# A change to a kernel

A Trainium2 kernel in raw Bass. Each change is traced through the code before it is run; then its result is given, and at the end why.

## The inputs

From the reference program:

~~~python
D_MODEL = 1024
BATCH = 1
SEQ = 512
DEPTH = 2
HEAD_DIM = 64
NSA_Q_HEADS = 6
NSA_KV_HEADS = 2
NSA_HPG = NSA_Q_HEADS // NSA_KV_HEADS
NSA_WIDTH = NSA_Q_HEADS * HEAD_DIM
N_BRANCH = 3
NSA_KV_COLS = N_BRANCH * 2 * NSA_KV_HEADS * HEAD_DIM
CMP_BLOCK = 32
CMP_STRIDE = 16
CMP_HIDDEN = 64
SEL_BLOCK = 64
SEL_TOP_N = 16
WINDOW = 512
FORCE_SCORE = 1.0e4
GLA_HEADS = 6
GLA_DK = 32
GLA_DV = 64
GLA_WIDTH = GLA_HEADS * GLA_DV
GLA_GATE_RANK = 16
GLA_GATE_NORM = 16.0
GLA_CHUNK = 64
POOL_WINDOWS = (2, 4, 8, 16)
POOL_GROUPS = 4
POOL_GROUP = 64
POOL_WIDTH = POOL_GROUPS * POOL_GROUP
MIX_WIDTH = NSA_WIDTH + GLA_WIDTH + POOL_WIDTH
SPLIT_SIZES = (NSA_WIDTH, NSA_KV_COLS, NSA_Q_HEADS * N_BRANCH,
               GLA_HEADS * GLA_DK, GLA_HEADS * GLA_DK, GLA_WIDTH, GLA_GATE_RANK, GLA_WIDTH,
               POOL_WIDTH)
P_IN = sum(SPLIT_SIZES)
D_FF = 4 * D_MODEL
ROPE_THETA = 500000.0
ROPE_DIM = HEAD_DIM // 4
Q_BLOCK = 128
SEL_Q_BLOCK = 32
LN_EPS = 1e-5
NA_QC = 16
def setup_inputs(seed=0):
    out = dict(first_inputs(seed))
    for name, value in second_inputs(seed + 1).items():
        if name != "x":
            out[name + "_2"] = value
    return out
def setup_inputs(seed=0):
    import zlib
    import numpy as np
    out = dict(_drawn_inputs(seed))
    spreads = {}
    factors = {'cmp_pos': 8.815,
     'gla_w_gate2': 2.931,
     'gla_b_gate': 8.0,
     'gla_norm_g': 22.282,
     'pool_scale': 25.904,
     'b_sink_2': 8.0}
    for name, (base, spread) in spreads.items():
        noise = np.random.default_rng([zlib.crc32(name.encode()), seed]).standard_normal(out[name].shape)
        drawn = base * np.exp(spread * noise) if base else spread * noise
        out[name] = __import__('jax').numpy.asarray(drawn.astype(out[name].dtype))
    for name, factor in factors.items():
        out[name] = (out[name] * factor).astype(out[name].dtype)
    return out
~~~

## The kernel

This version passes the check below. Parts that the changes do not touch are left out, as marked.

~~~python
from contextlib import ExitStack, contextmanager
import numpy as np
import concourse.bass as bass
from concourse import mybir
F32 = mybir.dt.float32
F32R = mybir.dt.float32r
ALU = mybir.AluOpType
ACT = mybir.ActivationFunctionType
AX = mybir.AxisListType
P = 128
S = 512
D = 1024
DC = D // P
QT = S // P
# ... lines 15 to 19 left out
HD = 64
N_CMP = 31
# ... lines 22 to 24 left out
N_PROJ = 21
# ... lines 26 to 40 left out
A_TILES, A_QK, A_PART, A_NEED = 9, 6, 3, 36
B_TILES, B_PART = ("k0", "v0", "q0", "q1", "k1", "q2", "q3", "v1", "q4", "q5", "q6", "q7"), 4
# ... lines 43 to 47 left out
N_PART = 6
PART_ORDER = [(m, j) for j in range(N_PART) for m in range(2)] + [(m, j) for m in range(2, DC) for j in range(N_PART)]
# ... lines 50 to 53 left out
PLACED = {
# ... lines 55 to 64 left out
    132: [("read_norm", 2)], 135: [("read_out", 2)], 138: [("pools", 0)], 144: [("scores", 0)],
    147: [("values_in", 0)], 149: [("exps", (0, i)) for i in range(5)], 150: [("scores", 1)], 153: [("norm", 0)],
# ... lines 67 to 88 left out
BY_ONE, BY_TWO, BY_THREE, GATED = together(1), together(2), together(3, 2), together(3, 4)
# ... lines 90 to 100 left out
def woven(n_tiles, part, turned, order, parts=None):
    at, due = 0, []
    n = yield
    while True:
        out_ = []
        for _ in range(n):
            if at < n_tiles * 8 + 8 * part:
                out_.append(("dense", at))
# ... lines 109 to 111 left out
                if at <= n_tiles * 8:
                    m, kc = order[at - 1] if at <= len(order) else divmod(at - 1, 8)
                    if kc == 7:
                        out_.append(("unit", m))
                        if turned(m):
# ... lines 117 to 125 left out
def plan_n(order):
    dense = woven(N_PROJ, N_PART, lambda d: False, order, PART_ORDER)
    next(dense)
    at = moved = passed = 0
    def take(n):
# ... lines 131 to 140 left out
        for _ in range(n):
# ... lines 142 to 146 left out
            yield from dense.send(1)
            at += 1
            yield from PLACED.get(at, ())
# ... lines 150 to 152 left out
    yield from take(156)
    for s in range(12):
        t = s % QT
        parts = [("exps", (s + 1, i)) for i in range(5 if t == 3 else 4)] if s < 11 else []
        groups = [(s, i) for i in range(t + 1)] + ([(s, QT)] if t == 0 else [])
        if s == 9:
            parts = parts[1:]
        if s == 9:
            yield from take(1)
        for n, g in enumerate(groups):
            if n:
                yield from take(1)
            yield "blocks", g
            if n == 0 and t == 0 and s:
                yield "out_lo", s // QT - 1
            if s in (2, 10):
                yield from (parts[:0], parts[:2], parts[2:])[n]
            else:
                yield from parts[len(parts) * n // len(groups):len(parts) * (n + 1) // len(groups)]
        if s < 11:
            yield "norm", s + 1
        if s < 10:
            yield "scores", s + 2
        yield from take((4, 3, 3 if s == 10 else 2, 4 if s < 11 else 1)[t])
        yield "values", s
        if s == 8:
            yield "exps", (10, 0)
# ... lines 180 to 184 left out
    yield from take(1)
    yield "out_lo", 2
    yield from take(99)
    yield "lower", DC - 1
def plan_a():
    dense = woven(4 * A_TILES, A_PART, lambda d: d % A_TILES >= A_QK, BY_THREE)
    next(dense)
    yield from dense.send(62)
    yield "scores", 0
    yield from dense.send(4)
    yield "exps", 0
    yield from dense.send(6)
    yield "norm", 0
    yield from dense.send(4)
    for s in range(16):
        n = (6, 6, 6) if s < 11 else (5, 5, 4) if s == 11 else (2, 2, 2)
        if s < 15:
            yield "scores", s + 1
        yield "blocks", (s, 0)
        if s % 4 == 0 and s:
            yield "out_lo", s // 4 - 1
        yield from dense.send(n[0])
        yield "blocks", (s, 1)
        if s < 15:
            yield "exps", s + 1
        yield from dense.send(n[1])
        yield "blocks", (s, 2)
        if s < 15:
            yield "norm", s + 1
        yield from dense.send(n[2])
        yield "values", s
        if s % 4 == 3:
            yield "out", s // 4
    yield from dense.send(99)
    yield "out_lo", 3
def plan_b():
    dense = woven(len(B_TILES), B_PART, lambda d: B_TILES[d][0] == "v", BY_THREE)
    next(dense)
    yield from dense.send(40)
    yield "scores", 0
    yield "exps", 0
    yield from dense.send(3)
# ... lines 227 to 256 stand in the diff
    return range(max(s % QT - 1, 0), min(s % QT + 2, QT))
class Count:
    def __init__(self, eng):
        self.eng, self.n, self.loops, self.homes = eng, {}, [], []
# ... lines 261 to 265 left out
    def at(self, name, back=0, div=1, mult=1):
        v = (self.n.get(name, 0) // div - back) * mult
        for i, per in self.loops:
            k = per.get(name, 0) // div * mult
            if k:
                v = i * k + v
        return v
# ... lines 273 to 301 left out
def build(nc, stream, x_t, p_t, small, vecs, tab1, tab_a, tab_b, consts, out):
    n_units = stream.shape[0]
    with ExitStack() as ctx:
        place = [16512]
        def at(name, shape, dt=F32, offset=None):
            size = int(np.prod(shape[1:])) * 4
            if offset is None:
                offset = place[0]
                place[0] += (size + 31) // 32 * 32
            return nc.alloc_sbuf_tensor_at(name, shape, dt, offset=offset)
# ... lines 312 to 368 left out
        assert o <= mix_at + FF2C * 2 * S * 4
        o = mix_at
        bk = [at(f"bk{i}", [P, S], offset=o + i * S * 4) for i in range(2)]; o += 2 * S * 4
        bq = [at(f"bq{i}", [P, S], offset=o + i * S * 4) for i in range(4)]; o += 4 * S * 4
# ... lines 373 to 380 stand in the diff
        emb = at("emb", [P, DC, S], offset=mix_at)
        apart_at = [mix_at + 6 * 2 * S * 4, y_at, mix_at + GO * S * 4, mix_at + 8 * 2 * S * 4]
        raw_apart = [at(f"raw_apart{i}", [P, UNIT], offset=o) for i, o in enumerate(apart_at)]
        wl_apart = [at(f"wl_apart{i}", [P, UNIT], F32R, offset=o) for i, o in enumerate(apart_at)]
        wh_apart = [at(f"wh_apart{i}", [P, UNIT], F32R, offset=o + UNIT * 4) for i, o in enumerate(apart_at)]
        mx1 = at("mx1", [P, 3, 2, 2])
        nm1 = at("nm1", [P, 3, 2, 2])
        dn1 = at("dn1", [P, 3, 2, 2])
# ... lines 389 to 398 stand in the diff
        taps = at("taps", [P, 64])
        assert place[0] <= 229368, place[0]
        bank = [ctx.enter_context(nc.psum_tensor(f"bank{i}", [P, S], F32)) for i in range(8)]
        raw_in = [sem(f"raw_in{i}") for i in range(4)]
# ... lines 403 to 424 left out
        turned, turn_read = sem("turned"), sem("turn_read")
# ... lines 426 to 444 left out
        e_done, p_scaled = sem("e_done"), sem("p_scaled")
        grp_done, grp_read = sem("grp_done"), sem("grp_read")
        v_done, o_hi, o_lo, part_done = sem("v_done"), sem("o_hi"), sem("o_lo"), sem("part_done")
# ... lines 448 to 468 left out
        def gv_t(rows, t, head):
            return proj[rows, GV + head // 2, t * P + head % 2 * HD:t * P + head % 2 * HD + HD]
# ... lines 471 to 474 left out
        def rows(g):
            return slice(g * HD, g * HD + HD)
        def chunk(t):
            return slice(t * P, t * P + P)
# ... lines 479 to 485 left out
            return ap.rearrange("p (r c j) -> p j c r", c=4, r=4)
        def b_home(d):
            kind, i = B_TILES[d][0], int(B_TILES[d][1])
            return bq[i % 4] if kind == "q" else bk[i] if kind == "k" else bvs
# ... lines 490 to 496 stand in the diff
            c = Count(sp)
            for n in range(n_units):
                if n == 1:
                    sp.wait_ge(h_in[2], 16)
# ... lines 501 to 518 left out
        def _(pool):
# ... lines 520 to 577 left out
            def link(ins):
                ins.then_inc(pool_step, 1)
                c.wait(pool_step)
            def window_sums(k):
# ... lines 582 to 590 left out
                for e in range(2):
                    r = slice(e * HD, e * HD + HD)
                    ins = pool.tensor_tensor(win[r, :], res[(2, 4, 8, 16)[2 * k + e]][r, :],
                                             tb1[r, T_ICNT + k * S:T_ICNT + k * S + S], ALU.mult)
                link(ins)
                pool.tensor_tensor(src, win[:, :], src, ALU.subtract).then_inc(pooled, 1)
                c.wait(pooled)
            def first_mixers(layer, order):
                c.start(banks_first)
                for stage, k in plan_n(order):
# ... lines 601 to 624 left out
                    elif stage in ("values_in", "blocks", "shift"):
# ... lines 626 to 711 left out
        def _(pe):
# ... lines 713 to 856 left out
            def turn(groups, banks=(4, 5)):
                for g in groups:
# ... lines 859 to 863 left out
                    mm.then_inc(turned, 1)
# ... lines 865 to 945 left out
            def scores(layer, s):
# ... lines 947 to 964 left out
            def blocks(s, k):
# ... lines 966 to 978 left out
            def values(layer, s):
# ... lines 980 to 1045 left out
            for layer in range(DEPTH):
# ... lines 1047 to 1049 left out
                for stage, k in plan_n(order):
                    if stage == "dense":
# ... lines 1052 to 1089 left out
                    elif stage == "scores":
                        scores(layer, k)
                    elif stage == "blocks":
                        if k in AWAKE:
                            stay_awake_in_next(AWAKE[k])
                        blocks(*k)
                    elif stage == "values":
                        values(layer, k)
# ... lines 1098 to 1126 left out
            def dense(n, n_tiles, part, o, outs0):
# ... lines 1128 to 1164 left out
            def group_bank():
                if c.n.get("group", 0):
                    pe.wait_ge(grp_read, c.n["group"])
                c.tick("group")
                return bank[6]
            def turn_values(src):
                dst = group_bank()
                for t in range(QT):
                    mm = pe.transpose(dst[:, chunk(t)], src[:, chunk(t)], ident[:, :])
                mm.then_inc(grp_done, 1)
            def scores_a(s):
                pair, t = divmod(s, QT)
                q_, k_ = aq[pair % 2][:, 0:3, chunk(t)], aq[pair % 2]
# ... lines 1178 to 1180 left out
                for g in range(2):
                    pe.matmul(bank[2 + g][:, :], q_[rows(g), 0], k_[rows(g), 3, :], start=True, stop=True)
                for i in range(2):
                    for g in range(2):
                        mm = pe.matmul(bank[4 + g][:, chunk(i)], q_[rows(g), 1 + i], k_[rows(g), 4 + i, chunk(t)],
                                       start=True, stop=True, skip_group_check=True)
                mm.then_inc(s_done, 1)
            def blocks_a(s, i):
# ... lines 1189 to 1191 left out
                for j in range(4):
                    g, k = divmod(4 * i + j, 6)
                    mm = pe.transpose(dst[:, chunk(j)], sca[s % 2][:, g, chunk(k)], ident[:, :])
                mm.then_inc(grp_done, 1)
            def values_a(s):
                pair, t = divmod(s, QT)
                pe.wait_ge(grp_read, c.n["group"])
# ... lines 1199 to 1201 left out
                for k in range(6):
                    for g in range(2):
                        mm = pe.matmul(bank[7][rows(g), chunk(t)], v_[:, k if k < 4 else t, max(k - 3, 0), rows(g)],
                                       pta[:, chunk(6 * g + k)], start=k == 0, stop=k == 5, skip_group_check=True)
                mm.then_inc(v_done, 1)
            def mixer_a():
                unit0[0] = c.n["unit"]
                c.start(banks_mixer)
                for stage, k in plan_a():
                    if stage == "dense":
                        dense(k, A_NEED, A_PART, ao, 0)
# ... lines 1213 to 1215 left out
                    elif stage == "scores":
                        scores_a(k)
                    elif stage == "blocks":
                        blocks_a(*k)
                    elif stage == "values":
                        values_a(k)
                rest(A_PART, 4, ao, 0)
            def scores_b(s):
                qc, t = divmod(s, QT)
                ks = slice(b_blocks(s)[0] * P, b_blocks(s)[-1] * P + P)
                pe.wait_ge(rotated, 4 * A_QK + b_ropes(qc))
# ... lines 1227 to 1230 left out
                for g in range(2):
                    mm = pe.matmul(bank[2 + 2 * (s % 2) + g][:, 0:len(b_blocks(s)) * P], bq[qc % 4][rows(g), chunk(t)],
                                   bk[qc // 4][rows(g), ks], start=True, stop=True)
                mm.then_inc(s_done, 1)
            def blocks_b(s, i):
                nb = len(b_blocks(s))
                if i == 0:
                    c.wait(p_scaled)
                dst = group_bank()
                for j in range(4 if nb == 2 else 3):
                    g, k = divmod(j, 2) if nb == 2 else (i, j)
                    mm = pe.transpose(dst[:, chunk(j)], b_scores(s, g)[:, chunk(k)], ident[:, :])
                mm.then_inc(grp_done, 1)
            def values_b(s):
                qc, t = divmod(s, QT)
                nb = len(b_blocks(s))
                pe.wait_ge(grp_read, c.n["group"])
                if t == 0:
                    pe.wait_ge(o_lo, 4 + qc)
                if s == 0:
# ... lines 1251 to 1257 stand in the diff
                unit0[0] = c.n["unit"]
                c.start(banks_mixer)
                for stage, k in plan_b():
                    if stage == "dense":
                        dense(k, len(B_TILES), B_PART, bo, 4)
# ... lines 1263 to 1265 left out
                    elif stage == "scores":
# ... lines 1267 to 1269 left out
                    elif stage == "blocks":
                        blocks_b(*k)
                    elif stage == "values":
# ... lines 1273 to 1327 left out
        def _(act):
            c = Count(act)
            def split(k=1):
                for _ in range(k):
                    n = c.n.get("split", 0)
                    if n < n_units:
# ... lines 1334 to 1338 left out
                        act.activation(high_of(n)[:, :], raw_of(n)[:, :], ACT.Copy).then_inc(hi_done, 1)
# ... lines 1340 to 1342 left out
            def link(ins):
                ins.then_inc(act_step, 1)
                c.wait(act_step)
            def rstd(src, e, dst=rs):
                link(act.activation(dst[:, :], src, ACT.Ln, bias=eps[:, e:e + 1]))
                act.activation(dst[:, :], dst[:, :], ACT.Exp, scale=-0.5).then_inc(rstd_ready, 1)
# ... lines 1349 to 1367 left out
            def layer_norm(g, b, to_x, after=None, wide=False):
                for k in range(DC):
                    c.wait(normed)
                    bias = vec[:, b + k:b + k + 1]
                    if to_x:
                        act.activation(x[:, k, 0, :], prod[k % 2][:, :], ACT.Identity, bias=bias).then_inc(x_hi, 1)
                        c.tick("affine")
                    act.activation(h[:, k, :], prod[k % 2][:, :], ACT.Identity, bias=bias).then_inc(affine, 1)
# ... lines 1376 to 1384 left out
            def pre_chunk(g, k, ready):
                c.wait(ready)
                act.activation(x[:, k, 0, :], h[:, k, :], ACT.Copy, scale=vec[:, g + k:g + k + 1]).then_inc(x_hi, 1)
# ... lines 1388 to 1437 left out
            for k in range(DC):
                if k % 2 == 0:
                    act.wait_ge(h_in[k // 2], 16)
                act.activation(x[:, k, 0, :], h[:, k, :], ACT.Copy).then_inc(x_hi, 1)
            split(2)
            act.wait_ge(consts_in, 48)
            for layer in range(DEPTH):
                def gate_log(i):
                    w, bg = (128, 64)[i], V_BG + 2 * layer + i
                    c.wait(z_done)
                    link(act.activation(gt[0][0:w, i, :], bank[6 + i][0:w, :], ACT.Abs, bias=vec[0:w, bg:bg + 1]))
                    link(act.activation(gt[0][0:w, i, :], gt[0][0:w, i, :], ACT.Exp, scale=-1.0))
                    act.activation(gt[0][0:w, i, :], gt[0][0:w, i, :], ACT.Ln, bias=1.0).then_inc(gk_act, 1)
                def grow(i):
                    w = (128, 64)[i]
                    c.wait(gk_done)
                    act.activation(gt[2][0:w, i, :], gt[0][0:w, i, :], ACT.Exp, scale=1.0 / 16).then_inc(gla_exp, 1)
                    act.activation(gt[1][0:w, i, :], gt[0][0:w, i, :], ACT.Exp, scale=-1.0 / 16).then_inc(gla_exp, 1)
                def end_exp(i):
                    w = (128, 64)[i]
                    c.wait(gk_done)
                    act.activation(gt[0][0:w, i, :], gt[0][0:w, i, :], ACT.Exp, scale=1.0 / 16).then_inc(gla_exp, 1)
                def silu(k):
                    if k:
                        c.wait(go_out)
                    link(act.activation(prod[0][:, :], proj[:, GO + k, :], ACT.Exp, scale=-1.0))
                    link(act.activation(prod[0][:, :], prod[0][:, :], ACT.Ln, bias=1.0))
                    act.activation(prod[0][:, :], prod[0][:, :], ACT.Exp, scale=-1.0).then_inc(go_silu, 1)
                def exps(s, i):
                    if i == QT:
                        c.wait(cmax_ready)
                        act.activation(scc[:, :, :], scc[:, :, :], ACT.Exp, scale=0.125).then_inc(cexp_done, 1)
# ... lines 1470 to 1472 left out
                    sc = sc1[s % 2][:, g, b, 0:(s % QT + 1) * P]
                    act.activation(sc, sc, ACT.Exp, bias=nm1[:, s % 3, g, b:b + 1], scale=0.125,
                                   accum_out=dn1[:, s % 3, g, b:b + 1]).then_inc(exp_done, 1)
                def copy_blocks(s, k):
# ... lines 1477 to 1480 left out
                    if k < QT:
                        act.activation(pt1[:, k * S:k * S + S], bank[6][:, :], ACT.Copy).then_inc(blk_read, 1)
                    else:
                        act.activation(ptc[:, :], bank[6][:, 0:2 * P], ACT.Copy).then_inc(blk_read, 1)
                c.start(banks_first)
                for stage, k in plan_n(BY_TWO if layer else BY_ONE):
# ... lines 1487 to 1502 left out
                    elif stage == "sigmoid" and k == 0:
                        act.wait_ge(turn_read, c.n["turn"])
                        act.activation(gate_c[:, :, :], gate_c[:, :, :], ACT.Exp, scale=-1.0).then_inc(gate_exp, 1)
                    elif stage == "hidden" and k == 1:
                        c.wait(cmp_bias)
                        act.activation(hid[:, :, 0:N_CMP], sq[1][:, 64:128].rearrange("p (a n) -> p a n", a=2)[:, :, 0:N_CMP],
                                       ACT.Exp, scale=-2.0 * 0.7978845608028654).then_inc(gate_exp, 1)
# ... lines 1510 to 1517 left out
                    elif stage == "pools":
                        for k in range(2):
                            c.wait(pool_mm)
                            ps = V_PS + 2 * layer + k
                            act.activation(proj[:, PU + k, :], bank[6 + k][:, :], ACT.Copy, scale=vec[:, ps:ps + 1]).then_inc(pool_read, 1)
                    elif stage == "values_in":
                        c.tick("group1")
                        act.wait_ge(blk_turned, c.n["group1"])
                        act.activation(vtok[:, :, k, :], bank[6][:, :].rearrange("p (t d) -> p t d", t=QT),
                                       ACT.Copy).then_inc(blk_read, 1)
                    elif stage == "mixed":
# ... lines 1529 to 1532 left out
                        act.activation(x[:, 3 + k, 0, :], proj[:, ch, :], ACT.Copy).then_inc(mx_hi, 1)
                    elif stage == "exps":
                        exps(*k)
                    elif stage == "blocks":
                        copy_blocks(*k)
                    elif stage == "shift":
                        c.tick("group1")
                        act.wait_ge(blk_turned, c.n["group1"])
                        act.activation(tmp[1][:, :], bank[6][:, :], ACT.Copy).then_inc(blk_read, 1)
                    elif stage == "out":
                        act.wait_ge(o_done, 12 * layer + 4 * k + 4)
                        act.activation(x[:, k, 0, :], bank[7][:, :], ACT.Copy).then_inc(ot_hi, 1)
# ... lines 1545 to 1558 left out
                def up4(i, counts=()):
                    for k in range(4):
# ... lines 1561 to 1565 left out
                        act.activation(mid[:, i * 4 + k, 0, :], prod[k % 2][:, :], ACT.Copy).then_inc(mid_hi, 1)
# ... lines 1567 to 1598 left out
            def ffn2(embed=False):
                def two(i, counts=()):
                    for k in range(2):
# ... lines 1602 to 1610 left out
                        act.activation(mid[:, i * 2 + k, 0, :], prod[k][:, :], ACT.Copy).then_inc(mid_hi, 1)
# ... lines 1612 to 1617 left out
                if embed:
                    c.wait(p_in, 16)
                    for k in range(2):
                        act.activation(px[:, k, 0, :], pf[:, k, :], ACT.Copy).then_inc(p_hi, 1)
# ... lines 1622 to 1634 left out
            def out_hi(dst, src, n):
                act.wait_ge(v_done, 4 * (n + 1))
                act.activation(dst, src, ACT.Copy).then_inc(o_hi, 1)
            def exps_a(s):
# ... lines 1639 to 1646 stand in the diff
                    if stage == "unit":
                        unit_over()
                        if k < A_NEED:
                            c.next_tile()
# ... lines 1651 to 1653 left out
                    elif stage == "turn":
                        c.tick("group")
                        act.wait_ge(grp_done, c.n["group"])
                        act.activation(av[k // A_TILES % 2][:, :, k % A_TILES - A_QK, :],
                                       bank[6][:, :].rearrange("p (t d) -> p t d", t=QT), ACT.Copy).then_inc(grp_read, 1)
                    elif stage == "exps":
                        exps_a(k)
                    elif stage == "blocks":
                        s, i = k
                        c.tick("group")
                        if i < 2:
                            act.wait_ge(grp_done, c.n["group"])
                            if s:
                                act.wait_ge(v_done, s)
                            act.activation(pta[:, i * S:i * S + S], bank[6][:, :], ACT.Copy).then_inc(grp_read, 1)
                    elif stage == "out":
                        out_hi(ungrouped(ao[:, k, 0, :]), grouped_src(bank[7][:, :]), k)
                rest(1)
# ... lines 1672 to 1680 stand in the diff
                    if stage == "unit":
                        unit_over()
                        if k < len(B_TILES):
                            c.next_tile()
# ... lines 1685 to 1687 left out
                    elif stage == "turn":
                        c.tick("group")
                        act.wait_ge(grp_done, c.n["group"])
                        act.activation(bv[int(B_TILES[k][1])][:, :, :], bank[6][:, :].rearrange("p (t d) -> p t d", t=QT),
                                       ACT.Copy).then_inc(grp_read, 1)
                    elif stage == "exps":
                        exps_b(k)
                    elif stage == "blocks":
                        s, i = k
# ... lines 1697 to 1704 stand in the diff
            for layer in range(DEPTH):
                g = V_RMS + 64 * layer
                if layer == 0:
                    pre_rstd()
# ... lines 1709 to 1718 left out
                def emb_out(n, j):
# ... lines 1720 to 1723 left out
                    act.activation(emb[:, 4 * n + j, :], bank[EMB_BANKS[n][j]][:, :], ACT.Copy).then_inc(emb_read, 1)
# ... lines 1725 to 1734 left out
                for k in range(DC):
# ... lines 1736 to 1752 left out
                    if k == DC - 2:
                        split()
                        if layer == DEPTH - 1:
                            for m in BY_POOL:
                                act.activation(y[:, m, :], y[:, m, :], ACT.Copy,
                                               scale=vec[:, g + 56 + m:g + 57 + m]).then_inc(y_scaled, 1)
# ... lines 1759 to 1765 left out
            link(act.activation(rs[:, :], bank[2][:, :], ACT.Ln, bias=eps[:, 1:2]))
            act.activation(bank[4][:, :], rs[:, :], ACT.Exp, scale=-0.5).then_inc(rstd_ready, 1)
            act.activation(rs_in[:, :], rs[:, :], ACT.Exp, scale=-0.5).then_inc(rs_copied, 1)
            for n, k in enumerate(BY_PE):
                c.wait(end_summed)
                act.activation(h[:, k, :], bank[END_BANKS[n]][:, :], ACT.Copy).then_inc(end_copied, 1)
        @block.vector
        def _(dve):
# ... lines 1774 to 1783 left out
            def link(ins):
                ins.then_inc(dve_step, 1)
                c.wait(dve_step)
            def free(ins):
                ins.then_inc(bank_free[c.next_tile()], 1)
# ... lines 1789 to 1902 left out
            def turned_into(dst, src, banks=(4, 5)):
                c.wait(turned)
# ... lines 1905 to 1919 left out
            def decay(i):
                settled()
                w, qc, kc = ((128, GQ, GK), (64, GQX, GKX))[i]
                c.wait(gla_exp, 2)
                link(dve.scalar_tensor_tensor(proj[0:w, qc, :], proj[0:w, qc, :], 32.0 ** -0.5, gt[2][0:w, i, :], ALU.mult, ALU.mult))
# ... lines 1925 to 1930 left out
            def end(i):
                w, kc = ((128, GK), (64, GKX))[i]
                c.wait(gla_exp)
                ins = dve.tensor_tensor(proj[0:w, kc, :], proj[0:w, kc, :], gt[0][0:w, i, :], ALU.mult)
                if i == 0:
                    link(ins)
                else:
                    ins.then_inc(gla_kend, 1)
            def states():
# ... lines 1940 to 1942 left out
                for n in range(1, 7):
                    for gi, w in enumerate((128, 64)):
                        ins = dve.scalar_tensor_tensor(
                            st_gla[0:w, n + 1, gi, :], st_gla[0:w, n, gi, :], prod[1][0:w, gi * 8 + n:gi * 8 + n + 1],
                            bank[(2, 3, 6, 7)[n % 2 * 2 + gi]][0:w, n // 2 * HD:n // 2 * HD + HD], ALU.mult, ALU.add)
                        if n < 6 or gi == 0:
                            link(ins)
                ins.then_inc(st_done, 1)
            def inside(t):
                c.wait(am_done)
                for hh in range(6):
                    ins = dve.scalar_tensor_tensor(
                        at_gla[:, t, hh, :], bank[(2, 3, 6, 7)[hh % 4]][:, hh // 4 * P:hh // 4 * P + P], 3.0e38,
                        tb1[:, T_GLA:T_GLA + P], ALU.min, ALU.mult)
                ins.then_inc(am_read, 1)
# ... lines 1958 to 1968 left out
            def fold(kind):
# ... lines 1970 to 1973 left out
                ins = dve.tensor_tensor(taps[:, cols], bank[5][:, cols], taps[:, cols], ALU.add)
                ins.then_inc(cmp_folded, 1)
                c.wait(cmp_folded)
            def hidden(k):
                z, u, t = (sq[1][:, i * 64:i * 64 + 64].rearrange("p (a n) -> p a n", a=2) for i in range(3))
                if k == 0:
                    dve.memset(vc_c[:, :, :], 0.0)
                    for kind in range(2):
                        ins = dve.tensor_scalar(z[:, kind, 0:N_CMP], taps[:, kind * 32:kind * 32 + N_CMP],
# ... lines 1983 to 1995 left out
                if k == 3:
                    c.wait(cmp_out)
                    dve.tensor_copy(kc_c[:, :], bank[7][:, 0:32])
                    for g in range(2):
                        for t in range(QT):
                            r = slice(t * 32, t * 32 + 32)
                            ins = dve.tensor_copy(vc_c[r, t, rows(g)], bank[(4, 5)[g]][r, P:P + HD])
                    ins.then_inc(cmp_ready, 1)
# ... lines 2004 to 2015 left out
            def scores(layer, s):
# ... lines 2017 to 2022 left out
                for b in range(2):
                    for g in range(2):
                        dve.tensor_tensor_reduce(
                            out=sc1[s % 2][:, g, b, 0:n], in0=bank[2 + 2 * b + g][:, 0:n], in1=caus, scale=1.0,
                            scalar=-3.0e38, op0=ALU.add, op1=ALU.max, accum_out=mx1[:, s % 3, g, b:b + 1]).then_inc(score_read, 1)
# ... lines 2028 to 2039 left out
            def norm_n(layer, s):
# ... lines 2041 to 2045 left out
                for b in range(2):
                    for g in range(2):
                        sc = sc1[s % 2][:, g, b, 0:(t + 1) * P]
                        ins = dve.tensor_scalar(sc, sc, rd1[:, s % 3, g, b:b + 1], None, ALU.mult)
                ins.then_inc(scaled, 1)
                if t == 0:
# ... lines 2052 to 2055 left out
                    link(dve.reciprocal(dnc[:, :, :], dnc[:, :, :]))
# ... lines 2057 to 2073 left out
            dve.tensor_scalar(nsink[:, :], vec[:, V_SINK:V_SINK + 16], -1.0, None, ALU.mult)
            dve.tensor_scalar(sink8[:, :], vec[:, V_SINK:V_SINK + 16], 8.0, None, ALU.mult)
# ... lines 2076 to 2090 left out
            for layer in range(DEPTH):
                c.start(banks_first)
                for stage, k in plan_n(BY_TWO if layer else BY_ONE):
# ... lines 2094 to 2127 left out
                    elif stage == "sigmoid" and k == 1:
                        c.wait(gate_exp)
                        link(dve.tensor_scalar(gate_c[:, :, :], gate_c[:, :, :], 1.0, None, ALU.add))
                        link(dve.reciprocal(gate_c[:, :, :], gate_c[:, :, :]))
# ... lines 2132 to 2152 left out
                    elif stage == "scores":
                        scores(layer, k)
                    elif stage == "blocks":
                        c.tick("group1")
                        c.n[f"n_step{k[0]}"] = c.n["group1"]
                    elif stage == "norm":
# ... lines 2159 to 2252 left out
            def trig(cos, sin, norm):
                c.wait(tab_in, 16)
                dve.tensor_tensor(cos, cos, norm, ALU.mult)
                dve.tensor_tensor(sin, sin, norm, ALU.mult).then_inc(trig_ready, 1)
# ... lines 2257 to 2292 left out
            def masked(dst, src, mask, mx_):
                dve.tensor_tensor_reduce(out=dst, in0=src, in1=mask, scale=1.0, scalar=-3.0e38, op0=ALU.add,
                                         op1=ALU.max, accum_out=mx_).then_inc(s_read, 1)
                c.wait(s_read)
            def scores_a(s):
                if s == 0:
                    c.wait(mask_in, 16)
                dve.wait_ge(s_done, s + 1)
                if s >= 2:
# ... lines 2302 to 2319 stand in the diff
                c.start(banks_mixer)
                for stage, k in plan_a():
                    if stage == "unit":
                        unit_over()
# ... lines 2324 to 2335 left out
                    elif stage == "turn":
                        c.tick("group")
                    elif stage == "scores":
                        scores_a(k)
                    elif stage == "blocks":
                        s, i = k
                        c.tick("group")
                        c.n[f"step{s}"] = c.n["group"]
                        if i == 2:
                            dve.wait_ge(grp_done, c.n["group"])
                            if s:
                                dve.wait_ge(v_done, s)
                            dve.tensor_copy(pta[:, 2 * S:3 * S], bank[6][:, :]).then_inc(grp_read, 1)
                    elif stage == "norm":
                        norm(k, 0, lambda g: sca[k % 2][:, g, :])
# ... lines 2351 to 2353 left out
            def scores_b(s):
                qc, t = divmod(s, QT)
                nb = len(b_blocks(s))
                h0 = qc // 4 * 8 + qc % 4
# ... lines 2358 to 2371 stand in the diff
                c.start(banks_mixer)
                def evict(k):
                    unit_over()
                    src = bank[c.peek()][:, :]
# ... lines 2376 to 2381 left out
                for stage, k in plan_b():
# ... lines 2383 to 2392 left out
                    elif stage == "turn":
                        c.tick("group")
                    elif stage == "scores":
# ... lines 2396 to 2401 left out
                    elif stage == "blocks":
                        c.tick("group")
                        c.n[f"step{k[0]}"] = c.n["group"]
                    elif stage == "norm":
                        norm(k, 16, lambda g: b_scores(k, g))
# ... lines 2407 to 2508 left out
def weight_stream(a):
    units = []
    z = np.zeros
    for l in range(DEPTH):
# ... lines 2513 to 2523 left out
        rows = []
        for c in range(3):
            rows += [wo[c * HD:c * HD + HD], wo[(3 + c) * HD:(4 + c) * HD]]
        wo = np.concatenate(rows + [wo[384:]], 0).reshape(DC, P, D)[list(MIXED)].reshape(D, D)
# ... lines 2528 to 2534 left out
    for l in range(DEPTH):
# ... lines 2536 to 2546 left out
        else:
            w, wo = a["b_wqkv_2"][0], a["b_wo_2"][0]
            rows, named = [], {}
            for c4 in range(2):
                cols = [w[:, 1024 + c4 * P:1024 + c4 * P + P], w[:, 1280 + c4 * P:1280 + c4 * P + P]]
                for c in range(4):
                    pair = [slice(hd * HD, hd * HD + HD) for hd in (8 * c4 + c, 8 * c4 + 4 + c)]
                    cols.append(np.concatenate([w[:, hd] for hd in pair], 1))
                    rows += [wo[hd] for hd in pair]
# ... lines 2556 to 2558 left out
            units += in_two(tiles(np.concatenate(rows, 0)), B_PART)
# ... lines 2560 to 2595 left out
def kernel(**inputs):
    import concourse.bacc as _bacc
    from concourse.bass_utils import run_bass_kernel_spmd as _run
# ... lines 2599 to 2614 left out
~~~

## The check

Each version is built for the chip and then run in the instruction-level simulator with its race detector on. The run must end, and the outputs must be finite and agree with the reference within bounds. A version can fail by a data race, a semaphore race, a deadlock, NaN or inf, wrong values, a read of memory that it has not written, or a refusal by the build. The simulator fills memory that was never written with NaN and refuses most reads of bytes that still belong to an earlier tile.

## Change 1, to the kernel above

~~~diff
--- before.py
+++ after.py
@@ -227,30 +227,38 @@
     yield "norm", 0
     yield "scores", 1
     yield from dense.send(3)
-    for s in range(32):
-        if s % 4 == 0 and s:
+    for s in range(0, 32, 2):
+        groups = [(i, g) for i in (s, s + 1) for g in range(len(b_blocks(i)) - 1)]
+        yield "blocks", groups[0]
+        if s == 0:
+            yield "exps", 1
+        else:
+            yield "values", s - 2
+            yield "values", s - 1
+            if s % 4 == 0:
+                yield "out", s // 4 - 1
+        for i in range(s + 2, min(s + 4, 32)):
+            yield "scores", i
+        if s == 0:
+            yield "norm", 1
+        elif s % 4 == 0:
             yield "out_lo", s // 4 - 1
-        if s == 0:
-            yield "blocks", (0, 0)
-            yield "exps", 1
-        if s < 30:
-            yield "scores", s + 2
-        if s:
-            yield "blocks", (s, 0)
-        if s < 31:
-            yield "norm", s + 1
-        n = 3 if s % 3 and s not in (25, 28, 31) else 2
-        if len(b_blocks(s)) == 3:
-            yield from dense.send(1)
-            yield "blocks", (s, 1)
-            yield from dense.send(n - 1)
-        else:
-            yield from dense.send(n)
+        few = 2 * s % 3 == 1 and s < 24
+        yield from dense.send(2 if few else 1)
+        yield "blocks", groups[1]
         if s < 30:
             yield "exps", s + 2
-        yield "values", s
-        if s % 4 == 3:
-            yield "out", s // 4
+        yield from dense.send(2)
+        yield "blocks", groups[2]
+        if s < 30:
+            yield "exps", s + 3
+            yield "norm", s + 2
+        yield from dense.send(2)
+        if s < 30:
+            yield "norm", s + 3
+    yield "values", 30
+    yield "values", 31
+    yield "out", 7
     yield from dense.send(99)
     yield "out_lo", 7
 def b_blocks(s):
@@ -373,8 +381,8 @@
         bvs = at("bvs", [P, S], offset=o); o += S * 4
         bv = [at(f"bv{i}", [P, QT, P], offset=o + i * QT * P * 4) for i in range(2)]; o += 2 * QT * P * 4
         tbb = at("tbb", [P, B_N], offset=o); o += B_N * 4
-        scb = [at(f"scb{i}", [P, 2, 3 * P + 8], offset=o + i * (6 * P + 16) * 4) for i in range(3)]; o += 3 * (6 * P + 16) * 4
-        ptb = at("ptb", [P, 6 * P], offset=o); o += 6 * P * 4
+        scb = [at(f"scb{i}", [P, 2, 3 * P + 8], offset=o + i * (6 * P + 16) * 4) for i in range(4)]; o += 4 * (6 * P + 16) * 4
+        ptb = [at(f"ptb{i}", [P, 6 * P], offset=o + i * 6 * P * 4) for i in range(2)]; o += 2 * 6 * P * 4
         o += (x_at - o) % 512
         bo = at("bo", [P, DC, 2, S], F32R, offset=o); o += DC * 2 * S * 4
         assert o <= mix_at + FF2C * 2 * S * 4
@@ -389,10 +397,10 @@
         rd1 = at("rd1", [P, 3, 2, 2])
         mxc = at("mxc", [P, 2, QT])
         dnc = at("dnc", [P, 2, QT])
-        mxs = at("mxs", [P, 3, 2, 2])
-        nms = at("nms", [P, 3, 2])
-        dns = at("dns", [P, 3, 2])
-        rdn = at("rdn", [P, 3, 2])
+        mxs = at("mxs", [P, 4, 2, 2])
+        nms = at("nms", [P, 4, 2])
+        dns = at("dns", [P, 4, 2])
+        rdn = at("rdn", [P, 4, 2])
         nsink = at("nsink", [P, 16])
         sink8 = at("sink8", [P, 16])
         eps = at("eps", [P, 2])
@@ -490,7 +498,7 @@
         def b_ropes(qc):
             return sum(n[0] != "v" for n in B_TILES[:B_TILES.index(f"q{qc}") + 1])
         def b_scores(s, g):
-            return scb[s % 3][:, g, (3 - len(b_blocks(s))) * P:3 * P]
+            return scb[s % 4][:, g, (3 - len(b_blocks(s))) * P:3 * P]
         block = ctx.enter_context(nc.Block())
         @block.sync
         def _(sp):
@@ -1251,7 +1259,7 @@
                     evicted(4)
                 for k, kt in enumerate(b_blocks(s)):
                     for g in range(2):
-                        mm = pe.matmul(bank[7][rows(g), chunk(t)], bv[qc // 4][:, kt, rows(g)], ptb[:, chunk(nb * g + k)],
+                        mm = pe.matmul(bank[7][rows(g), chunk(t)], bv[qc // 4][:, kt, rows(g)], ptb[s % 2][:, chunk(nb * g + k)],
                                        start=k == 0, stop=k == nb - 1, skip_group_check=True)
                 mm.then_inc(v_done, 1)
             def mixer_b():
@@ -1639,8 +1647,8 @@
                 act.wait_ge(m_ready, s + 1)
                 for g in range(2):
                     sc = sca[s % 2][:, g, :]
-                    act.activation(sc, sc, ACT.Exp, bias=nms[:, s % 3, g:g + 1], scale=0.125,
-                                   accum_out=dns[:, s % 3, g:g + 1]).then_inc(e_done, 1)
+                    act.activation(sc, sc, ACT.Exp, bias=nms[:, s % 4, g:g + 1], scale=0.125,
+                                   accum_out=dns[:, s % 4, g:g + 1]).then_inc(e_done, 1)
             def mixer_a():
                 c.start(banks_mixer)
                 for stage, k in plan_a():
@@ -1672,9 +1680,9 @@
             def exps_b(s):
                 act.wait_ge(m_ready, 16 + s + 1)
                 for g in range(2):
-                    sc = scb[s % 3][:, g, (3 - len(b_blocks(s))) * P:3 * P + 1]
-                    act.activation(sc, sc, ACT.Exp, bias=nms[:, s % 3, g:g + 1], scale=0.125,
-                                   accum_out=dns[:, s % 3, g:g + 1]).then_inc(e_done, 1)
+                    sc = scb[s % 4][:, g, (3 - len(b_blocks(s))) * P:3 * P + 1]
+                    act.activation(sc, sc, ACT.Exp, bias=nms[:, s % 4, g:g + 1], scale=0.125,
+                                   accum_out=dns[:, s % 4, g:g + 1]).then_inc(e_done, 1)
             def mixer_b():
                 c.start(banks_mixer)
                 for stage, k in plan_b():
@@ -1697,8 +1705,9 @@
                         w = (4 if len(b_blocks(s)) == 2 else 3) * P
                         c.tick("group")
                         act.wait_ge(grp_done, c.n["group"])
-                        act.wait_ge(v_done, 16 + s)
-                        act.activation(ptb[:, i * w:i * w + w], bank[6][:, 0:w], ACT.Copy).then_inc(grp_read, 1)
+                        if s >= 2:
+                            act.wait_ge(v_done, 16 + s - 1)
+                        act.activation(ptb[s % 2][:, i * w:i * w + w], bank[6][:, 0:w], ACT.Copy).then_inc(grp_read, 1)
                     elif stage == "out":
                         out_hi(bo[:, k, 0, :], bank[7][:, :], 4 + k)
                 rest(4)
@@ -2302,18 +2311,18 @@
                     dve.wait_ge(grp_done, c.n[f"step{s - 2}"])
                 for g in range(2):
                     masked(sca[s % 2][:, g, 0:S], bank[2 + g][:, :], tba[:, A_M0 + s % QT * S:A_M0 + s % QT * S + S],
-                           mxs[:, s % 3, g, 0:1])
+                           mxs[:, s % 4, g, 0:1])
                     masked(sca[s % 2][:, g, S:S + 2 * P], bank[4 + g][:, 0:2 * P], tba[:, A_M1:A_M1 + 2 * P],
-                           mxs[:, s % 3, g, 1:2])
+                           mxs[:, s % 4, g, 1:2])
                 for g in range(2):
-                    ins = dve.tensor_scalar(nms[:, s % 3, g:g + 1], mxs[:, s % 3, g, 0:1], mxs[:, s % 3, g, 1:2], -0.125,
+                    ins = dve.tensor_scalar(nms[:, s % 4, g:g + 1], mxs[:, s % 4, g, 0:1], mxs[:, s % 4, g, 1:2], -0.125,
                                             ALU.max, ALU.mult)
                 ins.then_inc(m_ready, 1)
             def norm(s, n, sc):
                 dve.wait_ge(e_done, 2 * (n + s + 1))
-                link(dve.reciprocal(rdn[:, s % 3, :], dns[:, s % 3, :]))
+                link(dve.reciprocal(rdn[:, s % 4, :], dns[:, s % 4, :]))
                 for g in range(2):
-                    ins = dve.tensor_scalar(sc(g), sc(g), rdn[:, s % 3, g:g + 1], None, ALU.mult)
+                    ins = dve.tensor_scalar(sc(g), sc(g), rdn[:, s % 4, g:g + 1], None, ALU.mult)
                 ins.then_inc(p_scaled, 1)
             def mixer_a():
                 trig(grouped(tba[:, A_COS:A_COS + S]), grouped(tba[:, A_SIN:A_SIN + S]), regrouped(rs_in[:, :]))
@@ -2358,14 +2367,14 @@
                 if s == 0:
                     c.wait(mask_in, 16)
                 dve.wait_ge(s_done, 16 + s + 1)
-                if s >= 3:
-                    dve.wait_ge(grp_done, c.n[f"step{s - 3}"])
-                dve.tensor_reduce(scb[s % 3][:, :, 3 * P], sink8[:, h0:h0 + 5:4].unsqueeze(2), AX.X, ALU.max)
+                if s >= 4:
+                    dve.wait_ge(grp_done, c.n[f"step{s - 4}"])
+                dve.tensor_reduce(scb[s % 4][:, :, 3 * P], sink8[:, h0:h0 + 5:4].unsqueeze(2), AX.X, ALU.max)
                 for g in range(2):
                     masked(b_scores(s, g), bank[2 + 2 * (s % 2) + g][:, 0:nb * P],
                            tbb[:, B_M + (b_blocks(s)[0] - t + 1) * P:B_M + (b_blocks(s)[0] - t + 1 + nb) * P],
-                           mxs[:, s % 3, g, 0:1])
-                dve.scalar_tensor_tensor(nms[:, s % 3, :], mxs[:, s % 3, :, 0], -0.125, nsink[:, h0:h0 + 5:4],
+                           mxs[:, s % 4, g, 0:1])
+                dve.scalar_tensor_tensor(nms[:, s % 4, :], mxs[:, s % 4, :, 0], -0.125, nsink[:, h0:h0 + 5:4],
                                          ALU.mult, ALU.min).then_inc(m_ready, 1)
             def mixer_b():
                 trig(tbb[:, B_COS:B_COS + S], tbb[:, B_SIN:B_SIN + S], rs_in[:, :])
~~~

### Trace

1. The hunks, in order.
- `plan_b`: one loop trip now covers two steps. It yields `blocks` `groups[0]`, then `values` s-2 and s-1, then `scores` s+2 and s+3, then the rest. `values` 30 and 31 and `out` 7 move after the loop.
- Buffers: `scb` goes from 3 to 4 slots. `ptb` goes from one tile to two of [128, 768]. `bo` moves up behind them.
- `mxs`, `nms`, `dns`, `rdn`: 3 to 4 slots.
- `b_scores`: `s % 4`.
- `values_b` (PE): reads `ptb[s % 2]`, bank 7.
- `exps_a`, `exps_b` (ACT): slot index `s % 4`.
- ACT `blocks` in `mixer_b`: writes `ptb[s % 2]`. Its wait changes from `v_done` ≥ 16+s to `v_done` ≥ 16+s-1, only for s ≥ 2.
- DVE `scores_a`, `norm`, `scores_b`: `s % 4`, and the `grp_done` wait is on `step{s - 4}`.

2. Group counts. `b_blocks` gives 2, 3, 3, 2 blocks for t = 0, 1, 2, 3. A pair starting at t=0 has groups (s,0), (s+1,0), (s+1,1). A pair starting at t=2 has (s,0), (s,1), (s+1,0). Both have three, so `groups[2]` always exists, and 16 trips yield 48 groups, as before.

3. Space. The growth is 784·4 = 3136 bytes for `scb` plus 3072 for `ptb`, 6208 in all, inside the region bounded by `assert o <= mix_at + FF2C * 2 * S * 4`. `FF2C` and `B_N` are in left-out lines, so this total cannot be formed. The small statistics tiles grow by a few dozen bytes against the 229368 limit, whose running total is not printed either.

4. Does DVE reuse a score slot too early? At trip s, `scores_b(s+2)` waits for `step{s-2}` and `scores_b(s+3)` for `step{s-1}`. Trip 2: scores 4 uses `step0` and scores 5 uses `step1`, both set in trip 0. Last use, trip 28: scores 30 and 31 use `step26` and `step27`, set in trip 26. The transposes have completed by then, since `grp_done` rides on the last transpose. The line `dve.wait_ge(grp_done, c.n[f"step{s - 4}"])` closes it.

5. Statistics slots. `nms` slot s%4 is rewritten after `norm(s-4)`, which waited on `e_done`. In trip s, norms up to s+1 have been issued before scores s+2 and s+3, which need norms s-2 and s-1. `dns` is written by ACT only after `m_ready` of step s, which DVE raises behind that norm. The reciprocal's read is linked before later DVE work. No early overwrite appears.

6. Are the rotated queries ready? Dense sends before the loop are 40+3+3 = 46. Trips send 5, or 6 for s = 2, 8, 14, 20. Before scores 12 (trip 10) there are 73 against 72 formerly; before scores 16, 83 against 83; before scores 20, 94 against 94; before scores 24, 105 against 104. No query is asked for at an earlier dense count at these points. For scores 4 (trip 2) the count is 51, and formerly at s=2 it was 46+2+3 = 51. The supply matches.

7. The `out_lo` chain. `values_b` at t=0 waits `o_lo` ≥ 4+qc. Values 4 is in trip 6; `out` 0 and `out_lo` 0 are in trip 4, behind values 3. That order holds.

8. The new order of `blocks` against `values` on PE. `blocks_b` calls `group_bank()`, which does `pe.wait_ge(grp_read, c.n["group"])` and then `c.tick("group")`. `values_b` begins with an unconditional `pe.wait_ge(grp_read, c.n["group"])`. Let G be the count on entering mixer B's step loop. Trip 0 makes the groups (0,0), (1,0), (1,1), plus any `turn` group that the weaving places there; call the count after trip 0 N. In trip 2, `blocks (2,0)` first waits `grp_read` ≥ N, transposes into bank 6, raises `grp_done` to N+1, and leaves `c.n["group"]` at N+1. `values 0` follows on the same queue and waits `grp_read` ≥ N+1.

9. Who raises `grp_read` to N+1? Only the ACT copy of (2,0). Its lines are `act.wait_ge(grp_done, c.n["group"])`, then, as s = 2, `act.wait_ge(v_done, 16 + s - 1)`, which is `v_done` ≥ 17, then the copy to `ptb[0]` with `.then_inc(grp_read, 1)`.

10. Who raises `v_done` to 17? Mixer A makes 16 increments, one per `values_a`. The 17th is the last matmul of `values_b(0)`, which stands behind the wait of step 8. So PE waits for ACT's copy of (2,0), and ACT waits for PE's values 0.

11. Could another increment break the cycle? The printed `v_done` increments are in `values_a` and `values_b` only. `out_hi` waits on `4 * (n + 1)`, which agrees with one increment per step. The printed `grp_read` increments come from ACT's `turn` and `blocks`, plus the DVE copy in mixer A. DVE in `mixer_b` only ticks `group` for turns and blocks. An extra increment would disturb the exact count that `group_bank` relies on.

12. Did the former order avoid this? Formerly `values s-1` was issued before `blocks (s,0)`. The ACT wait for 16+s was therefore met by a matmul already ahead on the PE queue. In the new order, values s-2 sits behind `blocks (s,0)`. The second `ptb` tile does not help, because (2,0) goes to `ptb[0]`, which values 0 still has to read. The ACT wait is itself needed for that reuse, and the PE wait covers one group too many.

13. Weighing. The race questions on scores, statistics and `o_lo` close. The space assertion stays undecided on left-out constants and is a smaller risk. The cycle of steps 8 to 10 depends on no timing: it is met in trip 2, the first trip with both a reused `ptb` slot and a `values` stage. The forecast is a hang, with PE at `grp_read` and ACT at `v_done` ≥ 17.

Verdict before the run: it deadlocks (chance of passing: 3 in 100).

### Result

The version deadlocked.

~~~text
DeadlockException: Deadlock detected!
simulate(): machine quiescent with 16 timeline(s) still parked — deadlock:
  core 0 I-1056: parked on SemWait { wait: SyncWait { sync_type: semaphore, id: 107, ant_name: Some("unit_done"), wait_mode: sem_ge_imm, wait_value: Some(447), wait_reg: None }, receive_overhead_ns: 0 }
  core 0 I-13137: parked on SemWait { wait: SyncWait { sync_type: semaphore, id: 204, ant_name: Some("grp_read"), wait_mode: sem_ge_imm, wait_value: Some(65), wait_reg: None }, receive_overhead_ns: 12 }
  core 0 I-1749: parked on SemWait { wait: SyncWait { sync_type: semaphore, id: 109, ant_name: Some("bank_free1"), wait_mode: sem_ge_imm, wait_value: Some(127), wait_reg: None }, receive_overhead_ns: 35 }
  core 0 I-18288: parked on SemWait { wait: SyncWait { sync_type: semaphore, id: 205, ant_name: Some("v_done"), wait_mode: sem_ge_imm, wait_value: Some(17), wait_reg: None }, receive_overhead_ns: 8 }
[cut]
~~~

## Trying a fix

Steps 8 to 10 found it. I-13137 (`grp_read` 65) is PE in `values_b(0)`: 48 blocks and 12 turns of mixer A, one turn and trip 0's three groups make N = 64. I-18288 (`v_done` 17) is ACT's copy of (2,0). `values_b` must exclude that newest group; `values_a` has no `blocks` group of a later step ahead of it.

~~~diff
--- before.py
+++ after.py
@@ -1253,5 +1253,5 @@
                 qc, t = divmod(s, QT)
                 nb = len(b_blocks(s))
-                pe.wait_ge(grp_read, c.n["group"])
+                pe.wait_ge(grp_read, c.n["group"] - (1 if s < 30 else 0))
                 if t == 0:
                     pe.wait_ge(o_lo, 4 + qc)
~~~

Values 0 now waits for 64, which `group_bank` has already waited for, so `v_done` reaches 17 and ACT's copy can run. Steps 30 and 31 have no later group and keep the full count. The copy's uncounted increment follows the transposes, hence the earlier wait, so it makes no semaphore race. The build already passed the space assertion. Left-out waits in `scores_b` and in the out-projection could still hide a second fault, a smaller risk. Chance of passing: 88 in 100.

The patched version passed the check.

The run confirms that releasing `values_b` from the newest group ends the cycle, and that no second fault stops this check; the patched version was not run on a chip. The patch cures the fault: ACT's guard on each `ptb` reuse stays. For s < 30 the new wait repeats one that `group_bank` made, so it adds no order and gives up nothing. The turn counted in N rests on left-out lines.

## Why change 1 failed

The code decides it: each increment stands behind a wait for the other. Before the change, the previous step's `values` was already ahead on PE's queue when ACT waited for it, so counting every group was harmless. ACT's queue is strict FIFO and PE reorders only LDWEIGHTS, the Trainium skill's TensorE page says, so a chip would hang too (not run).

The trace in hindsight. The forecast was right, by the real cause. Steps 8 to 10 decided it.

Step 3, "grow by a few dozen bytes against the 229368 limit", is false: `at` rounds to 32 bytes, so 48 and 64 both take 64, 24 and 32 both take 32, and the growth is 0.

Step 5, "In trip s, norms up to s+1 have been issued before scores s+2 and s+3", is false for s = 0, where `norm` 1 follows the scores. No slot of mixer B is reused there, and the norms of steps 14 and 15 of mixer A, the last users of slots 2 and 3, are earlier on DVE's queue, so its conclusion stands.

The 6208 bytes, the 48 groups and the trip sizes of step 6 recount correctly. Step 3 left the region assertion open on unseen constants; the patched version places the same tiles and passed, so the space suffices.

To carry over. When a schedule moves a consumer behind a newer producer stage on the same queue, recount every wait written against the running counter: where it takes in a group newer than the consumer's own, check that the engine granting that group is not waiting, directly or through others, for that consumer.
